# A change to a kernel

A Trainium2 kernel in Tile. Each change is traced through the code before it is run; then its result is given, and at the end why.

## The inputs

From the reference program:

~~~python
D_MODEL = 1024
BATCH = 1
SEQ = 1024
DEPTH = 1
D_MIX = D_MODEL
D_A = D_MIX // 2
D_B = D_MIX - D_A
HEAD_DIM = 64
N_GROUPS_A = D_A // HEAD_DIM
N_GROUPS_B = D_B // HEAD_DIM
K_SHORT = 3
K_CONFORMER = 31
K_FFN = 3
D_FF = 2816
D_IN = 3 * D_A + 2 * D_B
RMS_EPS = 1e-6
LN_EPS = 1e-5
kernel_name = "hybrid_shortconv_conformer_convffn_block"
_drawn_inputs = setup_inputs
def setup_inputs(seed: int = 0) -> dict:
    key = jax.random.key(seed)
    ks = jax.random.split(key, 16)
    f32 = jnp.float32
    def nrm(k, shape, scale):
        return jax.random.normal(k, shape, f32) * scale
    return {
        "x": jax.random.normal(ks[0], (BATCH, SEQ, D_MODEL), f32),
        "norm_mix_g": 1.0 + nrm(ks[1], (DEPTH, D_MODEL), 0.05),
        "w_in": nrm(ks[2], (DEPTH, D_MODEL, D_IN), D_MODEL ** -0.5),
        "conv_a_w": nrm(ks[3], (DEPTH, K_SHORT, D_A), K_SHORT ** -0.5),
        "conv_b_w": nrm(ks[4], (DEPTH, K_CONFORMER, D_B), K_CONFORMER ** -0.5),
        "conv_b_b": nrm(ks[5], (DEPTH, D_B), 0.02),
        "ln_b_g": 1.0 + nrm(ks[6], (DEPTH, D_B), 0.05),
        "ln_b_b": nrm(ks[7], (DEPTH, D_B), 0.02),
        "w_out": nrm(ks[8], (DEPTH, D_MIX, D_MODEL), D_MIX ** -0.5),
        "norm_ffn_g": 1.0 + nrm(ks[9], (DEPTH, D_MODEL), 0.05),
        "w_gate": nrm(ks[10], (DEPTH, D_MODEL, D_FF), D_MODEL ** -0.5),
        "w_up": nrm(ks[11], (DEPTH, D_MODEL, D_FF), D_MODEL ** -0.5),
        "conv_ffn_w": nrm(ks[12], (DEPTH, K_FFN, D_FF), K_FFN ** -0.5),
        "w_down": nrm(ks[13], (DEPTH, D_FF, D_MODEL), D_FF ** -0.5),
        "norm_final_g": 1.0 + nrm(ks[14], (D_MODEL,), 0.05),
    }
def setup_inputs(seed=0):
    import zlib
    import numpy as np
    out = dict(_drawn_inputs(seed))
    spreads = {}
    factors = {'conv_b_b': 4.19, 'ln_b_b': 7.642}
    for name, (base, spread) in spreads.items():
        noise = np.random.default_rng([zlib.crc32(name.encode()), seed]).standard_normal(out[name].shape)
        drawn = base * np.exp(spread * noise) if base else spread * noise
        out[name] = __import__('jax').numpy.asarray(drawn.astype(out[name].dtype))
    for name, factor in factors.items():
        out[name] = (out[name] * factor).astype(out[name].dtype)
    return out
~~~

## The kernel

This version passes the check below. Parts that the changes do not touch are left out, as marked.

~~~python
from contextlib import ExitStack
import concourse.bass as bass
import concourse.tile as tile
from concourse import mybir
from concourse._compat import with_exitstack
F32 = mybir.dt.float32
F32R = mybir.dt.float32r
AF = mybir.ActivationFunctionType
ALU = mybir.AluOpType
PSUM = bass.MemoryType.PSUM
P = 128
S = 1024
H = 512
D = 1024
KD = D // P
D_A = 512
NJ = D_A // P
NCT = 2560 // P
NF = 2816 // P
KC = 31
RMS_EPS = 1e-6
# ... lines 22 to 28 stand in the diff
WB, TB, NWU = 4, 5, 8
UW = S + 2 * UPAD
G_MIX, G_FFN, G_FIN = 0, 8, 16
W_A = 24
W_B = W_A + 3 * NJ
B_B = W_B + KC * NJ
LN_G = B_B + NJ
LN_B = LN_G + NJ
W_F = LN_B + NJ
NCONST = W_F + 3 * NF
@with_exitstack
def block_kernel(ctx: ExitStack, tc, xT, win01, win, wout, wgate, wup, wdown, consts, outT):
    nc = tc.nc
    def open_pool(name, bufs, side="left", **kw):
        return tc.alloc_tile_pool(name=name, bufs=bufs, side=side, reuse_waits="tile", **kw)
    cpool = open_pool("const", 1)
    apool = open_pool("arena", 1)
# ... lines 46 to 58 stand in the diff
    eps_r = cpool.tile([P, 1], F32, name="eps_r")
    eps_l = cpool.tile([P, 1], F32, name="eps_l")
    R = [apool.tile([P, 8, H], F32R, name=f"r{i}") for i in range(6)]
    u = ucp.tile([P, NJ * UW], F32, name="u")
    c = ucp.tile([P, NJ * S], F32, name="c")
    rr = rrp.tile([P, 2 * S], F32, name="rr")
    h1 = [(R[0], R[1]), (R[2], R[3])]
    yA = [R[4], R[5]]
    yB = [R[0], R[1]]
    xs = [c.rearrange("p (k t) -> p k t", t=H), u[:, : 8 * H].rearrange("p (k t) -> p k t", t=H)]
    ub = [u[:, i * UW : i * UW + S] for i in range(NJ)]
    cb = [c[:, i * S : i * S + S] for i in range(NJ)]
    xr = ub[:2] + cb + ub[2:]
    r1, rsq = rr[:, :S], rr[:, S:]
    r2 = r1
    def f32(ap):
        return ap.bitcast(F32)
    def pool(out, a, b, op):
        nc.gpsimd.tensor_tensor(out=out, in0=a, in1=b, op=op)
    def minus(eng, out, a, b):
        eng.tensor_tensor(out=out, in0=a, in1=b, op=ALU.subtract)
    def col(i):
        return cst[:, i : i + 1]
    def half(ap, h):
        return ap[h] if isinstance(ap, list) else ap[:, h * H : h * H + H]
    def scratch(name):
        return tmp.tile([P, S], F32, tag="t", name=name)
    def psum():
        return [ps.tile([P, H], F32, tag="mm", name="mm") for _ in range(2)]
    def urgent():
        return tc.high_priority(offset=3000)
    order = []
    for j in range(NJ):
        order += [("in", 16 + j), ("in", 12 + j)]
    for j in range(NJ):
        order += [("in", j), ("in", 8 + j), ("in", 4 + j)]
    N_IN = len(order)
    order += 2 * [("out", dt) for dt in range(KD)]
    N_OUT = len(order)
    def w_src(key):
        return (win if key[0] == "in" else wout)[key[1]]
    def hilo():
        return [wspl.tile([P, D], F32R, tag=t, name=t) for t in ("whi", "wlo")]
    def load_raw(p, tag, src, n=D):
        t = p.tile([P, n], F32, tag=tag, name=tag)
        nc.sync.dma_start(t, src)
        return t
    def split(y, hi, lo, lo_eng):
        nc.scalar.activation(hi, y, AF.Copy)
        minus(lo_eng, lo, y, f32(hi))
    prepped = {}
    def prep(idx):
        raw = load_raw(wraw, "raw", w_src(order[idx]))
        hi, lo = hilo()
        split(raw, hi, lo, nc.gpsimd if idx >= 6 else nc.vector)
        prepped[idx] = tuple(t.rearrange("p (k m) -> p k m", m=P) for t in (hi, lo))
    nprep = [0]
    def get(idx, ahead=2):
        while nprep[0] <= min(idx + ahead, len(order) - 1):
            prep(nprep[0])
            nprep[0] += 1
        return prepped[idx]
    def mm3(out, whi, wlo, hi, lo, first, last):
        nc.tensor.matmul(out, whi, hi, start=first, stop=False)
        nc.tensor.matmul(out, whi, lo, start=False, stop=False)
        nc.tensor.matmul(out, wlo, hi, start=False, stop=last)
    def mm_half(pt, w, acts, h):
        for k in range(KD):
            mm3(half(pt, h), w[0][:, k, :], w[1][:, k, :], *acts(h, k), k == 0, k == KD - 1)
    def mm_both(outs, ws, acts, hook=None):
        n = len(ws)
        for k, (wh, wl) in enumerate(ws):
            a = [acts(h, k) for h in range(2)]
            for w, z, s0, s1 in ((wh, 0, k == 0, False), (wh, 1, False, False), (wl, 0, False, k == n - 1)):
                for h in range(2):
                    nc.tensor.matmul(outs[h], w, a[h][z], start=s0, stop=s1)
            if hook:
                hook(k)
    def mm_tile(idx, acts, hook=None):
        whi, wlo = get(idx)
        pt = psum()
        mm_both(pt, [(whi[:, k, :], wlo[:, k, :]) for k in range(KD)], acts, hook)
        return pt
    def total_parts(a, eng):
        st = stp.tile([P, S], F32R, tag="st", name="st")
        hi, lo = st[:, :H], st[:, H:]
        nc.scalar.activation(hi, a, AF.Copy)
        minus(eng, lo, a, f32(hi))
        return hi, lo
    def total_of(hi, lo):
        m = psm.tile([P, H], F32, tag="sm", name="total")
# ... lines 150 to 152 left out
    def total(a, eng):
        return total_of(*total_parts(a, eng))
# ... lines 155 to 157 left out
    def a1(h, k):
# ... lines 159 to 163 left out
    nc.vector.memset(R[5][:, 0, :].bitcast(F32), 1.0)
    wu = psm.tile([P, H], F32, tag="sm", name="wu")
    for _ in range(NWU):
        nc.tensor.matmul(wu, ones_r, R[5][:, 0, :], start=True, stop=True)
    warm = cpool.tile([P, 1], F32, name="warm")
    nc.scalar.activation(warm, eps_r, AF.Sqrt)
    def load_h1(h, k):
        hi, lo = h1[h]
        x = xs[h][:, k, :]
        nc.scalar.activation(hi[:, k, :], x, AF.Copy, scale=col(G_MIX + k))
        nc.vector.scalar_tensor_tensor(lo[:, k, :], x, col(G_MIX + k), f32(hi[:, k, :]), ALU.mult, ALU.subtract)
    acc1 = [accp.tile([P, H], F32, tag=f"acc{h}", name=f"acc1{h}") for h in range(2)]
    def sq_h1(h, k):
# ... lines 177 to 179 left out
        else:
            sq = scratch("sq")
            nc.scalar.activation(sq[:, :H], x, AF.Square)
            eng = nc.gpsimd if h == 0 or k < 3 else nc.vector
            eng.tensor_tensor(out=acc1[h], in0=acc1[h], in1=sq[:, :H], op=ALU.add)
    def stat_h1(h):
        r = half(r1, h)
        std = scratch("std")[:, :H]
        rstd(total(acc1[h], nc.vector), std, r, eps_r, D)
        pool(half(rsq, h), r, r, ALU.mult)
    w01 = []
    for i in range(2):
        w01.append([wspl.tile([P, D], F32R, tag=t, name=f"{t}{i}").rearrange("p (k m) -> p k m", m=P) for t in ("whi", "wlo")])
    nprep[0] = 2
    raw01 = rr.rearrange("p (k i m) -> p k i m", i=2, m=P)
    def load_w01(a, b):
        nc.scalar.dma_start(raw01[:, a:b], win01[:, a:b])
    def split_w01(a, b):
        for i, (hi, lo) in enumerate(w01):
# ... lines 199 to 213 left out
    with tc.manual_schedule(engines={nc.tensor.engine}):
        for h in range(2):
            for k in range(KD):
# ... lines 217 to 221 left out
                for wz, xz in ((0, 0), (0, 1), (1, 0)):
                    for pt, w in zip((pg, pv), w01):
                        nc.tensor.matmul(pt[h], w[wz][:, k, :], a1(h, k)[xz], start=k + wz + xz == 0, stop=k == KD - 1 and wz == 1)
                sq_h1(h, k)
                if h == 1 and k == 3:
                    with urgent():
                        stat_h1(0)
        def late_stat(k):
            if k == 5:
                with urgent():
                    stat_h1(1)
        pg1 = mm_tile(2, a1, late_stat)
    def uj(j, a, n):
        return u[:, j * UW + a : j * UW + a + n]
    def b_tile(j, pg, pv):
        t = scratch(f"g{j}")
        with urgent():
            for h in range(2):
                g, r = half(t, h), half(r1, h)
# ... lines 241 to 244 left out
    for j in range(NJ):
        nc.gpsimd.memset(uj(j, 0, UPAD), 0.0)
        nc.gpsimd.memset(uj(j, UPAD + S, UPAD), 0.0)
    def conv_b(j, h, dve=True):
        fin = half(cb[j], h)
        acc = psm.tile([P, H], F32, tag="sm", name="cv") if dve else fin
        for k in range(KC):
            src = uj(j, UPAD + h * H + k - KC // 2, H)
            w = col(W_B + j * KC + k)
            if k == 0:
                nc.scalar.activation(acc, src, AF.Identity, scale=w, bias=col(B_B + j))
            elif not dve:
                t = accp.tile([P, H], F32, tag=f"acc{k % 2}", name="tap")
                nc.scalar.activation(t, src, AF.Copy, scale=w)
                pool(acc, acc, t, ALU.add)
            else:
                nc.vector.scalar_tensor_tensor(fin if k == KC - 1 else acc, src, w, acc, ALU.mult, ALU.add)
# ... lines 262 to 266 left out
                if next(g, 0) == 0:
                    gens.remove(g)
    def late():
        return tc.high_priority(offset=-LATE)
    LATE = 1200
    for j in range(NJ):
        if j:
            pg = pg1 if j == 1 else mm_tile(2 * j, a1)
            pv = mm_tile(2 * j + 1, a1)
        b_tile(j, pg, pv)
        with late():
            if j == 0:
                run(conv_b(0, 0), conv_b(0, 1))
            if j == 2:
                run(conv_b(1, 0), conv_b(2, 0))
            if j == 3:
                run(conv_b(3, 0), conv_b(2, 1))
                run(conv_b(3, 1))
            if j == 1:
                run(conv_b(1, 1, False))
    for j in range(NJ):
        base = 2 * NJ + 3 * j
        ph = mm_tile(base, a1)
        m = scratch(f"m{j}")
        y = scratch(f"y{j}")
        with urgent():
            for h in range(2):
                nc.scalar.activation(half(m, h), ph[h], AF.Copy)
        pc = mm_tile(base + 1, a1)
        with urgent():
            for h in range(2):
                nc.vector.tensor_tensor(out=half(m, h), in0=pc[h], in1=half(m, h), op=ALU.mult)
            pool(m, m, rsq, ALU.mult)
            nc.scalar.activation(y, m, AF.Copy, scale=col(W_A + 3 * j + 1))
            nc.vector.scalar_tensor_tensor(y[:, 1:], m[:, : S - 1], col(W_A + 3 * j), y[:, 1:], ALU.mult, ALU.add)
            nc.vector.scalar_tensor_tensor(y[:, : S - 1], m[:, 1:], col(W_A + 3 * j + 2), y[:, : S - 1], ALU.mult, ALU.add)
            pool(y, y, r1, ALU.mult)
        pb = mm_tile(base + 2, a1)
        with urgent():
            for h in range(2):
                nc.vector.tensor_tensor(out=half(y, h), in0=pb[h], in1=half(y, h), op=ALU.mult)
                split(half(y, h), yA[h][:, j, :], yA[h][:, NJ + j, :], nc.gpsimd)
    def layernorm(h):
        cc = [half(cb[j], h) for j in range(NJ)]
        s, std = half(ub[2 * h], 0), half(ub[2 * h], 1)
        q, r = half(ub[2 * h + 1], 0), half(ub[2 * h + 1], 1)
        nc.vector.tensor_tensor(out=s, in0=cc[0], in1=cc[1], op=ALU.add)
        nc.vector.tensor_tensor(out=s, in0=s, in1=cc[2], op=ALU.add)
        nc.vector.tensor_tensor(out=s, in0=s, in1=cc[3], op=ALU.add)
        m = total(s, nc.vector)
        for j in range(NJ):
            nc.vector.scalar_tensor_tensor(cc[j], m, -1.0 / D_A, cc[j], ALU.mult, ALU.add)
            nc.scalar.activation(q if j == 0 else s, cc[j], AF.Square)
            if j:
                nc.vector.tensor_tensor(out=q, in0=q, in1=s, op=ALU.add)
        rstd(total(q, nc.vector), std, r, eps_l, D_A)
        for j in range(NJ):
            nc.vector.tensor_tensor(out=cc[j], in0=cc[j], in1=r, op=ALU.mult)
            nc.scalar.activation(cc[j], cc[j], AF.Silu, scale=col(LN_G + j), bias=col(LN_B + j))
            split(cc[j], yB[h][:, j, :], yB[h][:, NJ + j, :], nc.vector)
    def y_of(h, k):
        t, j = (yA, k) if k < NJ else (yB, k - NJ)
        return t[h][:, j, :], t[h][:, NJ + j, :]
    def out_mm(pt, e, w, h, ks):
        for k in ks:
            mm3(half(pt, e), w[0][:, k, :], w[1][:, k, :], *y_of(h, k), k == 0, k == KD - 1)
    x2d = dpool.tile([KD, P, S], F32, name="x2d")
    yd = {o: dpool.tile([P, NCH * PPC, H], F32, name=f"yd{o}") for o in OPS}
    ytail = dpool.tile([NTAIL, P, S], F32, name="ytail")
    def out_done(pt, dt, h, acc):
        x = half(xr[dt], h)
        with urgent():
            nc.vector.tensor_tensor(out=x, in0=half(pt, dt % 2), in1=x, op=ALU.add)
        nc.sync.dma_start(x2d[dt, :, h * H : h * H + H], x)
        if dt == 0:
            nc.scalar.activation(acc, x, AF.Square)
        else:
            sq = scratch("sq")
            nc.scalar.activation(sq[:, :H], x, AF.Square)
            if h == 0:
# ... lines 347 to 353 stand in the diff
        for d in ds:
            nc.vector.scalar_tensor_tensor(blk(d, h), blk(d, h), col(G_FFN + d), half(r2, h), ALU.mult, ALU.mult)
    def to_op(o, d0, h):
        for i in range(4):
            split(blk(d0 + i, h), xop[o][:, i, :], xop[o][:, 4 + i, :], nc.vector)
    def diff(d0, d1, dst, eng):
        for i in range(4):
            (da, ha), (db, hb), (dd, hd) = d0, d1, dst
            eng.tensor_tensor(out=blk(dd + i, hd), in0=blk(da + i, ha), in1=blk(db + i, hb), op=ALU.subtract)
    def stat_r2(h, acc):
        std = scratch("std")[:, :H]
        rstd(total(acc, nc.vector), std, half(r2, h), eps_r, D)
    HEAD = 4
    accs2 = [accp.tile([P, H], F32, tag=f"acc{h}", name=f"acc2{h}") for h in range(2)]
    for h in range(2):
        pts, ws = {}, {}
        def start(dt):
            ws[dt] = get(N_IN + 8 * h + dt, 0 if h == 0 and dt < HEAD else 2)
            if dt % 2 == 0:
                pts[dt // 2] = psum()
        head = HEAD if h == 0 else 0
        for dt in range(head):
            start(dt)
            out_mm(pts[dt // 2], dt % 2, ws[dt], h, range(NJ - 1))
        if h == 0:
            with urgent():
                layernorm(0)
            layernorm(1)
        for dt in range(KD):
            nc.sync.dma_start(half(xr[dt], h), xT[h, :, dt])
            if dt >= head:
                start(dt)
            out_mm(pts[dt // 2], dt % 2, ws[dt], h, range(NJ - 1 if dt < head else 0, KD))
            out_done(pts[dt // 2], dt, h, accs2[h])
            if h == 1 and dt == 1:
                stat_r2(0, accs2[0])
                norm_x(0, range(KD))
                to_op("B11", 0, 0)
                to_op("B21", 4, 0)
    def g_job(f):
        raw = load_raw(wraw, "raw", wgate[f])
        hl = hilo()
# ... lines 396 to 458 stand in the diff
                x = self.x(o, k)
                for wz, xz in ((0, 0), (0, 1), (1, 0)):
# ... lines 461 to 508 stand in the diff
    def ff_done(f, g, v):
        cc = tt()
        w = W_F + 3 * f
        nc.scalar.activation(cc, g, AF.Copy, scale=col(w + 1))
        nc.vector.scalar_tensor_tensor(cc[:, 1:], g[:, : S - 1], col(w), cc[:, 1:], ALU.mult, ALU.add)
        nc.vector.scalar_tensor_tensor(cc[:, : S - 1], g[:, 1:], col(w + 2), cc[:, : S - 1], ALU.mult, ALU.add)
        nc.scalar.activation(cc, cc, AF.Silu)
        nc.vector.tensor_tensor(out=cc, in0=v, in1=cc, op=ALU.mult)
        if f >= NF - NTAIL:
            nc.sync.dma_start(ytail[f - (NF - NTAIL)], cc)
            return
        ys[f] = cc
        if f % 2 == 0:
            return
        ye, yo, t12, t34 = ys.pop(f - 1), ys.pop(f), tt(), tt()
        pool(half(t12, 0), half(ye, 1), half(ye, 0), ALU.subtract)
        pool(half(t12, 1), half(yo, 1), half(t12, 0), ALU.subtract)
        pool(half(t34, 0), half(yo, 1), half(ye, 1), ALU.subtract)
# ... lines 527 to 587 stand in the diff
        for e in range(2):
            nc.sync.dma_start(
# ... lines 590 to 658 stand in the diff
            tw[d] = parts(sl, 0, NTAIL)
# ... lines 660 to 672 stand in the diff
    def scale(d, h):
        x = half(xf[d], h)
        nc.scalar.activation(x, x, AF.Copy, scale=col(G_FIN + d))
    def done(b, d, h):
        x = half(xf[d], h)
        nc.vector.tensor_tensor(out=x, in0=b, in1=x, op=ALU.add)
        sq = scr("sq")[:, :H] if d else accs[h]
        nc.scalar.activation(sq, x, AF.Square)
        if d:
            nc.vector.tensor_tensor(out=accs[h], in0=accs[h], in1=sq, op=ALU.add)
    def fin(d, h, a, b, eng):
        x = xf[d][:, h * H + a : h * H + b]
        eng.tensor_tensor(out=x, in0=x, in1=rf[:, h * H + a : h * H + b], op=ALU.mult)
# ... lines 686 to 697 stand in the diff
            b = bank("y")
            tail_mm(b, d, 1)
            if d == 1:
                m0 = total3(*hp)
            done(b, d, 1)
            scale(d, 1)
            if d == 0:
                hp = total3_parts(accs[0])
            if d == 1:
                std = scr("std")[:, :H]
                nc.scalar.activation(std, m0, AF.Sqrt, bias=eps_r, scale=1.0 / D)
            if d == 2:
                nc.vector.reciprocal(rf[:, :H], std)
                for dd in range(KD):
                    fin(dd, 0, 0, H, nc.gpsimd)
                    if dd % 2:
                        store(dd // 2, 0, 0, H)
        last = bank("y")
        tail_mm(last, KD - 1, 1)
        x = half(xf[KD - 1], 1)
        sq, std = scr("sq")[:, :H], scr("std")[:, :H]
        ms = []
        for a, b in PIECES:
            nc.vector.tensor_tensor(out=x[:, a:b], in0=last[:, a:b], in1=x[:, a:b], op=ALU.add)
            nc.vector.tensor_tensor(out=sq[:, a:b], in0=x[:, a:b], in1=x[:, a:b], op=ALU.mult)
            m = bank("total")
            nc.tensor.matmul(m[:, a:b], ones, accs[1][:, a:b], start=True, stop=False)
            nc.tensor.matmul(m[:, a:b], ones, sq[:, a:b], start=False, stop=True)
            ms.append(m)
        for (a, b), m in zip(PIECES, ms):
            nc.scalar.activation(std[:, a:b], m[:, a:b], AF.Sqrt, bias=eps_r, scale=1.0 / D)
            if a == 0:
                scale(KD - 1, 1)
            nc.vector.reciprocal(rf[:, H + a : H + b], std[:, a:b])
            for d0, eng in ((0, nc.vector), (4, nc.gpsimd)):
                for d in range(d0, d0 + 4):
# ... lines 734 to 740 stand in the diff
    import concourse.bacc as bacc
    from concourse.bass_utils import run_bass_kernel_spmd
    a = {k: np.asarray(v) for k, v in inputs.items()}
    def cols(w, n):
        return w.reshape(KD, P, n, P).transpose(2, 1, 0, 3).reshape(n, P, D)
    def per(v, n):
        return v.reshape(n, P).T
    def taps(w, n):
        return w.reshape(-1, n, P).transpose(2, 1, 0).reshape(P, -1)
    win = cols(a["w_in"][0], NCT)
    arrays = {
        "xT": a["x"][0].T.reshape(KD, P, 2, H).transpose(2, 1, 0, 3),
        "win01": win[[16, 12]].reshape(2, P, KD, P).transpose(1, 2, 0, 3),
        "win": win,
        "wout": cols(a["w_out"][0], KD),
        "wgate": cols(a["w_gate"][0], NF),
        "wup": cols(a["w_up"][0], NF),
        "wdown": a["w_down"][0].reshape(NF, P, KD, P).transpose(2, 1, 0, 3),
        "consts": np.concatenate(
            [
                per(a["norm_mix_g"][0], KD),
                per(a["norm_ffn_g"][0], KD),
                per(a["norm_final_g"], KD),
                taps(a["conv_a_w"][0], NJ),
                taps(a["conv_b_w"][0], NJ),
                per(a["conv_b_b"][0], NJ),
                per(a["ln_b_g"][0], NJ),
                per(a["ln_b_b"][0], NJ),
                taps(a["conv_ffn_w"][0], NF),
            ],
            axis=1,
        ),
    }
    arrays = {k: np.ascontiguousarray(v) for k, v in arrays.items()}
    nc = bacc.Bacc("TRN2", target_bir_lowering=False, num_devices=1)
    args = [nc.dram_tensor(k, v.shape, F32, kind="ExternalInput").ap() for k, v in arrays.items()]
    out = nc.dram_tensor("outT", (KD, P, S), F32, kind="ExternalOutput").ap()
    with tile.TileContext(nc, schedule_with_timeline_sim=True) as tc:
        block_kernel(tc, *args, out)
    r = run_bass_kernel_spmd(nc, [arrays], core_ids=[0])
    y = r.results[0]["outT"].reshape(D, S).T
    return np.ascontiguousarray(y)[None]
~~~

## The check

Each version is built for the chip and then run in the instruction-level simulator with its race detector on. The run must end, and the outputs must be finite and agree with the reference within bounds. A version can fail by a data race, a semaphore race, a deadlock, NaN or inf, wrong values, a read of memory that it has not written, or a refusal by the build. The simulator fills memory that was never written with NaN and refuses most reads of bytes that still belong to an earlier tile. Tile gives a tile its slot at its first write; tiles of one tag take their slots in the order in which the code first writes them, while other ready work may be reordered; a deadlock over slots is found when the kernel is built. The race detector takes semaphore waits and drains, with what follows from them, as order. Queue order serves between TensorE's matmuls and transposes, except in the row-tile case below; on another engine it does not order a compute instruction's write after an earlier compute instruction's read, whatever the distance. It also counts as data races, when nothing orders them, two engines on one PSUM bank and 32-partition quadrant, reads included; two matmuls from different row tiles of one tiling mode into one bank and quadrant; and two Pool instructions in which different Q7 cores both read or both write the same 16 partitions, the cores being counted from each operand's start partition. A wait on an engine's compute instruction covers its earlier compute instructions. Most reads of SBUF or PSUM bytes last written under another tensor's name are refused, padding included.

## Change 1, to the kernel above

~~~diff
--- before.py
+++ after.py
@@ -22,7 +22,7 @@
 LN_EPS = 1e-5
 NCH, PPC = 3, 3
 NTAIL = NF - 2 * NCH * PPC
-NHEAD = 3
+NHEAD = 4
 UPAD = 16
 PIECES = [(0, 192), (192, 384), (384, 512)]
 OPS = ("B11", "B21", "T1", "T2", "T4", "T3", "B22")
@@ -46,13 +46,13 @@
     wraw = open_pool("wraw", 2)
     wspl = open_pool("wspl", WB)
     dpool = tc.alloc_tile_pool(name="dram", bufs=1, space=bass.MemoryType.DRAM)
+    ps = open_pool("ps", 6, space=PSUM)
+    psm = open_pool("psm", 2, space=PSUM)
     ucp = open_pool("uc", 1, side="right")
+    rrp = open_pool("rr", 1, side="right")
     tmp = open_pool("tmp", TB)
     accp = open_pool("accp", 1)
     stp = open_pool("stp", 1)
-    rrp = open_pool("rr", 1)
-    ps = open_pool("ps", 6, space=PSUM)
-    psm = open_pool("psm", 2, space=PSUM)
     cst = cpool.tile([P, NCONST], F32, name="cst")
     ones = cpool.tile([P, P], F32, name="ones")
     ones_r = cpool.tile([P, P], F32R, name="ones_r")
@@ -347,7 +347,7 @@
                 pool(acc, acc, sq[:, :H], ALU.add)
             else:
                 nc.vector.tensor_tensor(out=acc, in0=acc, in1=sq[:, :H], op=ALU.add)
-    xop = {"B11": R[2], "B21": R[3], "T1": R[0], "T2": R[4], "T4": R[1], "T3": R[5]}
+    xop = {"B11": R[2], "B21": R[3], "T1": R[0], "T4": R[4], "T3": R[1], "B22": R[5]}
     def blk(d, h):
         return half(xr[d], h)
     def norm_x(h, ds):
@@ -396,63 +396,45 @@
         split(raw, *hl, nc.vector)
         return raw, hl
     gj = {f: g_job(f) for f in range(NHEAD)}
-    with urgent():
-        stat_r2(1, accs2[1])
-        norm_x(1, range(4))
-        diff((0, 1), (0, 0), (0, 0), nc.vector)
-        to_op("T1", 0, 0)
-        norm_x(1, range(4, KD))
-    for p in (psm, ps, rrp, stp, accp, tmp):
-        p.release()
-    pf = open_pool("pf", 8, space=PSUM)
-    xo6 = open_pool("xo6", 1)
-    wsum = open_pool("wsum", 2)
-    rup = open_pool("rup", 1)
-    cpy = open_pool("cpy", 2)
-    xop["B22"] = xo6.tile([P, 8, H], F32R, name="xb22")
-    with urgent():
-        diff((4, 1), (0, 0), (0, 0), nc.vector)
-        to_op("T2", 0, 0)
-        diff((0, 0), (4, 0), (4, 0), nc.gpsimd)
-        diff((4, 1), (0, 1), (0, 1), nc.gpsimd)
-        to_op("T4", 4, 0)
-        to_op("T3", 0, 1)
-        to_op("B22", 4, 1)
-    ucp.release()
-    tp = open_pool("t", 6, side="right")
-    a22p = open_pool("a22", 2, side="right")
     def parts(hl, a, n):
         return [t[:, a : a + n * P].rearrange("p (k m) -> p k m", m=P) for t in hl]
     def g_parts(hl, n):
         return {"A11": parts(hl, 0, n), "A12": parts(hl, n * P, n)}
-    def s_job(n, g, v, sums, apool22):
-        w = n * P
-        s12 = sums.tile([P, 2 * w], F32, tag="s", name="s12")
-        s34 = sums.tile([P, 2 * w], F32, tag="s", name="s34")
-        pool(s12[:, :w], v[:, :w], v[:, w : 2 * w], ALU.add)
-        pool(s12[:, w:], s12[:, :w], g[:, :w], ALU.subtract)
-        pool(s34[:, :w], g[:, :w], v[:, :w], ALU.subtract)
-        pool(s34[:, w:], g[:, w : 2 * w], s12[:, w:], ALU.subtract)
-        h12 = [t[:, : 2 * w] for t in hilo()]
-        split(s12, *h12, nc.vector)
-        h22 = [apool22.tile([P, w], F32R, tag=t, name=t) for t in ("ahi", "alo")]
-        split(v[:, w : 2 * w], *h22, nc.vector)
-        h34 = [t[:, : 2 * w] for t in hilo()]
-        split(s34, *h34, nc.vector)
-        return {
-            "S1": parts(h12, 0, n), "S2": parts(h12, w, n), "S3": parts(h34, 0, n), "S4": parts(h34, w, n),
-            "A22": parts(h22, 0, n),
-        }
+    class Sums:
+        def __init__(self, n, eng=None):
+            self.n, self.w, self.eng = n, n * P, eng or nc.gpsimd
+        def sum_of(self, a, b, op):
+            t = wsum.tile([P, H], F32, tag="s", name="s")[:, : self.w]
+            self.eng.tensor_tensor(out=t, in0=a, in1=b, op=op)
+            return t
+        def first(self, g, v):
+            w, h12 = self.w, hilo()
+            s1 = self.sum_of(v[:, :w], v[:, w : 2 * w], ALU.add)
+            self.s2 = self.sum_of(s1, g[:, :w], ALU.subtract)
+            for i, s in enumerate((s1, self.s2)):
+                split(s, *[t[:, i * w : i * w + w] for t in h12], nc.vector)
+            return {"S1": parts(h12, 0, self.n), "S2": parts(h12, w, self.n)}
+        def second(self, g, v, pool22=None):
+            w = self.w
+            h22 = [pool22.tile([P, H], F32R, tag=t, name=t) for t in ("ahi", "alo")] if pool22 else hilo()
+            split(v[:, w : 2 * w], *[t[:, :w] for t in h22], nc.vector)
+            h34 = hilo()
+            s4 = self.sum_of(g[:, w : 2 * w], self.s2, ALU.subtract)
+            s3 = self.sum_of(g[:, :w], v[:, :w], ALU.subtract)
+            for i, s in enumerate((s3, s4)):
+                split(s, *[t[:, i * w : i * w + w] for t in h34], nc.vector)
+            return {"A22": parts(h22, 0, self.n), "S3": parts(h34, 0, self.n), "S4": parts(h34, w, self.n)}
     def bank(name):
-        return pf.tile([P, H], F32, tag="b", name=name)
-    def copy_of(b, name, p):
-        t = p.tile([P, H], F32, tag="c", name=name)
+        return ps.tile([P, H], F32, tag="mm", name=name)
+    def bank2(name):
+        return psm.tile([P, H], F32, tag="sm", name=name)
+    def copy_of(b, name):
+        t = cpy.tile([P, H], F32, tag="c", name=name)
         nc.scalar.activation(t, b, AF.Copy)
         return t
     class Pair:
-        def __init__(self, n, x, emit, done, cp):
-            self.n, self.x, self.emit, self.done, self.cp = n, x, emit, done, cp
-            self.w = {}
+        def __init__(self, n, x):
+            self.n, self.x, self.w = n, x, {}
         def mul(self, out, s, o, first=True):
             w, n = self.w[s], self.n
             for k in range(n):
@@ -461,48 +443,40 @@
                     nc.tensor.matmul(
                         out, w[wz][:, k, :], x[xz], start=first and k + wz + xz == 0,
                         stop=k == n - 1 and wz == 1, skip_group_check=not first)
-        def m1(self):
+        def m1(self, copy=True):
             self.a = bank("a")
             self.mul(self.a, "A11", "B11")
+            if copy:
+                with urgent():
+                    self.after1()
+        def m2(self):
+            self.b = bank2("b")
+            self.mul(self.b, "A12", "B21")
             with urgent():
-                self.a0 = copy_of(self.a, "a0", self.cp)
-        def m2(self):
-            b = bank("b")
-            self.mul(b, "A12", "B21")
-            with urgent():
-                self.emit(0, 0, self.a0, b, ALU.add)
+                self.after2()
         def m5(self):
             self.c = bank("c")
             self.mul(self.c, "S1", "T1")
-        def rest(self):
+            with urgent():
+                self.after5()
+        def m6(self):
             self.mul(self.a, "S2", "T2", False)
             with urgent():
-                self.a1 = copy_of(self.a, "a1", self.cp)
-            d = bank("d")
-            self.mul(d, "A22", "T4")
+                self.after6()
+        def m4(self):
+            self.d = bank2("d")
+            self.mul(self.d, "A22", "T4")
+            with urgent():
+                self.after4()
+        def m7(self):
             self.mul(self.a, "S3", "T3", False)
             with urgent():
-                a2 = copy_of(self.a, "a2", self.cp)
-                self.emit(1, 1, a2, self.c, ALU.add)
-                self.emit(1, 0, a2, d, ALU.subtract)
+                self.after7()
         def m3(self):
             self.mul(self.c, "S4", "B22", False)
             with urgent():
-                self.emit(0, 1, self.a1, self.c, ALU.add)
+                self.after3()
             self.done()
-    pending = []
-    def flush():
-        if pending:
-            pending.pop().m3()
-    def step(p, begun=False):
-        if not begun:
-            p.m1()
-        flush()
-        if not begun:
-            p.m2()
-            p.m5()
-        p.rest()
-        pending.append(p)
     ys = {}
     def tt():
         return tp.tile([P, S], F32, tag="t", name="t")
@@ -527,61 +501,148 @@
         pool(half(t34, 1), half(t12, 1), half(yo, 0), ALU.subtract)
         for o, t, h in (("B11", ye, 0), ("B21", yo, 0), ("T1", t12, 0), ("T2", t12, 1), ("T3", t34, 0), ("T4", t34, 1), ("B22", yo, 1)):
             nc.sync.dma_start(yd[o][:, f // 2, :], half(t, h))
-    def ff_pair(f):
-        gv = {}
-        def emit(m, h, a, b, op):
-            if m not in gv:
-                gv[m] = tt()
-            nc.vector.tensor_tensor(out=half(gv[m], h), in0=a, in1=b, op=op)
-        p = Pair(4, lambda o, k: (xop[o][:, k, :], xop[o][:, 4 + k, :]), emit, lambda: ff_done(f, gv[0], gv[1]), cpy)
-        return p
-    def ff_sums(f, raw=None):
-        if raw is None:
-            raw = load_raw(wraw, "raw", wgate[f])
-        return s_job(4, raw, load_raw(rup, "up", wup[f]), wsum, a22p)
-    fp = [ff_pair(f) for f in range(NF)]
+    class Ffn(Pair):
+        def __init__(self, f):
+            super().__init__(4, lambda o, k: (xop[o][:, k, :], xop[o][:, 4 + k, :]))
+            self.f, self.g, self.v, self.held = f, None, None, f < NHEAD
+        def add(self, out, a, b, op=ALU.add):
+            nc.vector.tensor_tensor(out=out, in0=a, in1=b, op=op)
+        def after1(self):
+            self.a0 = copy_of(self.a, "a0")
+        def after2(self):
+            if self.held:
+                self.add(self.a0, self.a0, self.b)
+            else:
+                self.g = tt()
+                self.add(half(self.g, 0), self.a0, self.b)
+        def after5(self):
+            pass
+        def after6(self):
+            self.a1 = copy_of(self.a, "a1")
+        def after4(self):
+            pass
+        def after7(self):
+            a2 = copy_of(self.a, "a2")
+            self.v = tt()
+            self.add(half(self.v, 1), a2, self.c)
+            self.add(half(self.v, 0), a2, self.d, ALU.subtract)
+            if self.held:
+                self.g = tt()
+                nc.scalar.activation(half(self.g, 0), self.a0, AF.Copy)
+        def after3(self):
+            self.add(half(self.g, 1), self.a1, self.c)
+        def done(self):
+            ff_done(self.f, self.g, self.v)
+    fp = [Ffn(f) for f in range(NF)]
     for f in range(NHEAD):
         fp[f].w.update(g_parts(gj[f][1], 4))
+    def raw_g(f):
+        return load_raw(wraw, "raw", wgate[f])
+    def raw_u(f):
+        return load_raw(rup, "up", wup[f])
+    def ff_sums(f, raw):
+        up, s = raw_u(f), Sums(4)
+        fp[f].w.update(s.first(raw, up))
+        fp[f].w.update(s.second(raw, up, a22p))
     def ff_prep(f):
         raw, hl = g_job(f)
         fp[f].w.update(g_parts(hl, 4))
-        fp[f].w.update(ff_sums(f, raw))
-    for f in range(NHEAD):
-        fp[f].m1()
-        fp[f].m2()
-    for f in range(2):
-        fp[f].w.update(ff_sums(f))
-        fp[f].m5()
+        ff_sums(f, raw)
+    V = nc.vector
+    both = {nc.tensor.engine, V.engine}
+    with tc.manual_schedule(engines=both):
+        fp[0].m1(copy=False)
+        with urgent():
+            stat_r2(1, accs2[1])
+            norm_x(1, range(4))
+            diff((0, 1), (0, 0), (0, 0), V)
+            to_op("T1", 0, 0)
+    for p in (stp, accp, tmp):
+        p.release()
+    wsum = open_pool("wsum", 3)
+    rup = open_pool("rup", 1)
+    cpy = open_pool("cpy", 5)
+    with tc.manual_schedule(engines=both):
+        with urgent():
+            fp[0].after1()
+        fp[0].m2()
+        fp[1].m1()
+        fp[1].m2()
+        sums = [Sums(4, V), Sums(4, V)]
+        rg = [raw_g(0), raw_g(1)]
+        for f in range(2):
+            fp[f].w.update(sums[f].first(rg[f], raw_u(f)))
+        with urgent():
+            norm_x(1, range(4, KD))
+            diff((4, 1), (0, 0), (0, 0), V)
+    rrp.release()
+    xo6 = open_pool("xo6", 1)
+    xop["T2"] = xo6.tile([P, 8, H], F32R, name="xt2")
+    with tc.manual_schedule(engines=both):
+        with urgent():
+            to_op("T2", 0, 0)
+        for f in range(2, NHEAD):
+            fp[f].m1()
+            fp[f].m2()
+        for f in range(2):
+            fp[f].m5()
+        fp[0].w.update(sums[0].second(rg[0], raw_u(0)))
+        with urgent():
+            diff((0, 0), (4, 0), (4, 0), V)
+            to_op("T4", 4, 0)
+            diff((4, 1), (0, 1), (0, 1), V)
+            to_op("T3", 0, 1)
+        fp[0].m6()
+        fp[1].m6()
+        fp[0].m4()
+        fp[1].w.update(sums[1].second(rg[1], raw_u(1)))
+        with urgent():
+            to_op("B22", 4, 1)
+    ucp.release()
+    a22p = open_pool("a22", 2, side="right")
+    tp = open_pool("t", 6, side="right")
     with tc.manual_schedule(engines={nc.tensor.engine}):
-        for f in range(NF):
-            if f == 1:
-                fp[2].w.update(ff_sums(2))
-            if f + 1 < NF and f + 1 >= NHEAD:
-                ff_prep(f + 1)
-            if f == 2:
-                flush()
-                fp[f].m5()
-            step(fp[f], f < NHEAD)
-        flush()
-    for p in (a22p, tp, cpy, rup, wsum, xo6):
-        p.release()
+        ff_sums(2, raw_g(2))
+        fp[0].m7()
+        fp[1].m4()
+        fp[0].m3()
+        fp[1].m7()
+        for f in range(2, NF):
+            p = fp[f]
+            if f + 1 < NF:
+                if f + 1 < NHEAD:
+                    ff_sums(f + 1, raw_g(f + 1))
+                else:
+                    ff_prep(f + 1)
+            if f < NHEAD:
+                p.m5()
+                fp[f - 1].m3()
+            else:
+                p.m1()
+                fp[f - 1].m3()
+                p.m2()
+                p.m5()
+            p.m6()
+            p.m4()
+            p.m7()
+        fp[-1].m3()
+    xo6.release()
+    tp.release()
     xrp = open_pool("xr", 1, side="right")
     xd = [xrp.tile([P, 2, S], F32, name=f"xd{i}") for i in range(4)]
-    dsum = open_pool("dsum", 2)
-    d22 = open_pool("d22", 2)
-    dcp = open_pool("dcp", 3)
-    ysp = open_pool("ys", 2)
-    drp = open_pool("drp", 1)
+    ysp = open_pool("ys", 4)
     W3 = PPC * P
     rblocks = [R[i][:, j, :] for i in (2, 3, 0, 4, 1, 5) for j in range(8)]
     def xblock(o, k, z):
         return rblocks[OPS.index(o) * 2 * PPC + z * PPC + k]
+    def stage(src):
+        t = ysp.tile([P, H], F32, tag="ys", name="ys")
+        nc.sync.dma_start(t, src)
+        return t
     def load_ops(ch, ops):
         for o in ops:
-            t = ysp.tile([P, PPC, H], F32, tag="ys", name="ys")
-            nc.sync.dma_start(t, yd[o][:, ch * PPC : ch * PPC + PPC, :])
             for k in range(PPC):
-                split(t[:, k, :], xblock(o, k, 0), xblock(o, k, 1), nc.vector)
+                split(stage(yd[o][:, ch * PPC + k, :]), xblock(o, k, 0), xblock(o, k, 1), nc.vector)
     def load_d(p, tag, d, ch):
         t = p.tile([P, 2 * W3], F32, tag=tag, name=tag)
         f0 = 2 * PPC * ch
@@ -590,69 +651,85 @@
                 t[:, e * W3 : e * W3 + W3].rearrange("p (f m) -> p f m", m=P),
                 wdown[d, :, f0 : f0 + 2 * PPC].rearrange("p (f e) m -> p e f m", e=2)[:, e])
         return t
-    def down_prep(ch, dp):
-        raw = load_d(wraw, "raw", 2 * dp, ch)
-        hl = [t[:, : 2 * W3] for t in hilo()]
-        split(raw, *hl, nc.vector)
-        w = g_parts(hl, PPC)
-        w.update(s_job(PPC, raw, load_d(drp, "dr", 2 * dp + 1, ch), dsum, d22))
-        return w
-    def down_pair(dp, w):
-        def emit(m, h, a, b, op):
-            x = half(xd[dp][:, m, :], h)
-            pool(x, x, a, ALU.add)
-            nc.vector.tensor_tensor(out=x, in0=x, in1=b, op=op)
-        p = Pair(PPC, lambda o, k: (xblock(o, k, 0), xblock(o, k, 1)), emit, lambda: None, dcp)
-        p.w = w
-        return p
-    steps = [(ch, dp) for ch in range(NCH) for dp in range(4)]
+    class Down(Pair):
+        def __init__(self, ch, dp):
+            super().__init__(PPC, lambda o, k: (xblock(o, k, 0), xblock(o, k, 1)))
+            self.ch, self.dp = ch, dp
+        def prep1(self):
+            self.raw = load_d(wraw, "raw", 2 * self.dp, self.ch)
+            hl = [t[:, : 2 * W3] for t in hilo()]
+            split(self.raw, *hl, nc.vector)
+            self.w.update(g_parts(hl, PPC))
+        def prep2(self):
+            v, s = load_d(rup, "up", 2 * self.dp + 1, self.ch), Sums(PPC)
+            self.w.update(s.first(self.raw, v))
+            self.w.update(s.second(self.raw, v, a22p))
+        def out(self, m, h):
+            return half(xd[self.dp][:, m, :], h)
+        def add(self, m, h, b, op=ALU.add):
+            nc.vector.tensor_tensor(out=self.out(m, h), in0=self.out(m, h), in1=b, op=op)
+        def add_copy(self, m, h, t):
+            pool(self.out(m, h), self.out(m, h), t, ALU.add)
+        def after1(self):
+            self.add_copy(0, 0, copy_of(self.a, "a0"))
+        def after2(self):
+            self.add(0, 0, self.b)
+        def after5(self):
+            self.add(1, 1, self.c)
+        def after6(self):
+            self.add(0, 1, self.a)
+        def after4(self):
+            self.add(1, 0, self.d, ALU.subtract)
+        def after7(self):
+            a2 = copy_of(self.a, "a2")
+            self.add_copy(1, 1, a2)
+            self.add_copy(1, 0, a2)
+        def after3(self):
+            self.add(0, 1, self.c)
+        def done(self):
+            pass
+    couples = [[Down(ch, 2 * i + e) for e in range(2)] for ch in range(NCH) for i in range(2)]
+    def down_prep(i):
+        for p in couples[i]:
+            p.prep1()
+        for p in couples[i]:
+            p.prep2()
     with tc.manual_schedule(engines={nc.tensor.engine}):
         load_ops(0, OPS)
-        dw = {steps[0]: down_prep(*steps[0])}
-        for i, (ch, dp) in enumerate(steps):
+        down_prep(0)
+        for i, pair in enumerate(couples):
+            ch = pair[0].ch
             if ch == 0:
-                for e in range(2):
-                    nc.sync.dma_start(xd[dp][:, e, :], x2d[2 * dp + e])
-            if i + 1 < len(steps):
-                dw[steps[i + 1]] = down_prep(*steps[i + 1])
-            p = down_pair(dp, dw[ch, dp])
-            p.m1()
-            flush()
-            if dp == 0 and ch:
+                for p in pair:
+                    for e in range(2):
+                        nc.sync.dma_start(xd[p.dp][:, e, :], x2d[2 * p.dp + e])
+            for p in pair:
+                p.m1()
+            if i:
+                for p in couples[i - 1]:
+                    p.m3()
+            if ch and i % 2 == 0:
                 load_ops(ch, OPS[-1:])
-            p.m2()
-            p.m5()
-            p.rest()
-            pending.append(p)
-            if dp == 3 and ch + 1 < NCH:
+            if i + 1 < len(couples):
+                down_prep(i + 1)
+            for step in ("m2", "m5", "m6", "m4", "m7"):
+                for p in pair:
+                    getattr(p, step)()
+            if i % 2 and ch + 1 < NCH:
                 load_ops(ch + 1, OPS[:-1])
-        flush()
-    for p in (drp, ysp, dcp, d22, dsum):
-        p.release()
-    tq = open_pool("tq", 4)
-    acc3 = open_pool("acc3", 1)
-    st3 = open_pool("st3", 1)
-    yst = open_pool("yst", 2)
-    xf = [xd[d // 2][:, d % 2, :] for d in range(KD)]
-    rf = acc3.tile([P, S], F32, name="rf")
     free = rblocks[42:] + rblocks[:10]
     def yblock(h, i, z):
         return free[h * 8 + 2 * i + z]
-    for h in range(2):
+    def load_tail(h):
         for i in range(NTAIL):
-            t = yst.tile([P, H], F32, tag="y", name="y")
-            nc.sync.dma_start(t, ytail[i, :, h * H : h * H + H])
-            split(t, yblock(h, i, 0), yblock(h, i, 1), nc.vector)
-    def scr(name):
-        return tq.tile([P, S], F32, tag="t", name=name)
+            split(stage(ytail[i, :, h * H : h * H + H]), yblock(h, i, 0), yblock(h, i, 1), nc.vector)
     tw = {}
     def tail_prep(dp):
+        hl = hilo()
         for e in range(2):
             d = 2 * dp + e
             raw = wraw.tile([P, NTAIL * P], F32, tag="raw", name="rawt")
             nc.sync.dma_start(raw.rearrange("p (f m) -> p f m", m=P), wdown[d, :, NF - NTAIL :])
-            if e == 0:
-                hl = hilo()
             a = e * NTAIL * P
             sl = [t[:, a : a + NTAIL * P] for t in hl]
             split(raw, *sl, nc.vector)
@@ -660,13 +737,32 @@
     def tail_mm(b, d, h):
         for i in range(NTAIL):
             mm3(b, tw[d][0][:, i, :], tw[d][1][:, i, :], yblock(h, i, 0), yblock(h, i, 1), i == 0, i == NTAIL - 1)
+    load_tail(0)
+    tail_prep(0)
+    b0 = []
+    with tc.manual_schedule(engines={nc.tensor.engine}):
+        for d in range(2):
+            b0.append(bank("y"))
+            tail_mm(b0[d], d, 0)
+        for p in couples[-1]:
+            p.m3()
+    load_tail(1)
+    for p in (ysp, cpy, rup, wsum):
+        p.release()
+    tq = open_pool("tq", 4)
+    acc3 = open_pool("acc3", 1)
+    st3 = open_pool("st3", 1)
+    xf = [xd[d // 2][:, d % 2, :] for d in range(KD)]
+    rf = acc3.tile([P, S], F32, name="rf")
+    def scr(name):
+        return tq.tile([P, S], F32, tag="t", name=name)
     accs = [acc3.tile([P, H], F32, name=f"acc3{h}") for h in range(2)]
     def total3_parts(a):
         st = st3.tile([P, S], F32R, tag="st", name="st")
         split(a, st[:, :H], st[:, H:], nc.vector)
         return st[:, :H], st[:, H:]
     def total3(hi, lo):
-        m = bank("total")
+        m = bank2("total")
         nc.tensor.matmul(m, ones_r, hi, start=True, stop=False)
         nc.tensor.matmul(m, ones_r, lo, start=False, stop=True)
         return m
@@ -686,12 +782,14 @@
     def store(dp, h, a, b):
         src = xd[dp][:, :, h * H + a : h * H + b]
         nc.sync.dma_start(outT[2 * dp : 2 * dp + 2, :, h * H + a : h * H + b].rearrange("k p t -> p k t"), src)
-    for dp in range(4):
-        tail_prep(dp)
-        for d in (2 * dp, 2 * dp + 1):
-            b = bank("y")
-            tail_mm(b, d, 0)
-            done(b, d, 0)
+    with tc.manual_schedule(engines={nc.tensor.engine}):
+        for d in range(KD):
+            if d >= 2:
+                if d % 2 == 0:
+                    tail_prep(d // 2)
+                b0.append(bank("y"))
+                tail_mm(b0[d], d, 0)
+            done(b0[d], d, 0)
             scale(d, 0)
     with tc.manual_schedule(engines={e.engine for e in (nc.tensor, nc.vector, nc.scalar, nc.gpsimd)}):
         for d in range(KD - 1):
@@ -734,7 +832,7 @@
                     fin(d, 1, a, b, eng)
                 for dp in (d0 // 2, d0 // 2 + 1):
                     store(dp, 1, a, b)
-    for p in (yst, st3, acc3, tq, xrp, pf, dpool, wspl, wraw, apool, cpool):
+    for p in (st3, acc3, tq, xrp, a22p, psm, ps, dpool, wspl, wraw, apool, cpool):
         p.release()
 def kernel(**inputs):
     import numpy as np
~~~

### Trace

1. The hunks, in order.
- `NHEAD` goes from 3 to 4: four `g_job` calls, tags `raw` (2 slots) and `whi`/`wlo` (`WB` = 4).
- The pools are reordered. `rr` moves to the right side; `ps` (6 banks) and `psm` (2 banks) stay open, and `pf` is removed.
- `xop`: T4 in R[4], T3 in R[1], B22 in R[5], T2 in `xo6`.
- `Sums` replaces `s_job`: `wsum` has 3 slots of [P,H], and A22 comes from `hilo()` when no `pool22` is given.
- `Pair` splits into m1 to m7; b and d come from `bank2` (`psm`).
- The FFN head is rewritten under `manual_schedule` on TensorE and VectorE; `cpy` has 5 slots, `rup` 1.
- The down phase works in couples, with `ysp` at 4 slots and `cpy`, `rup`, `wsum`, `a22p` reused.
- The tail starts early with `b0`; the releases change.

2. SBUF space, KiB per partition. Constant on the left: R 6×16 = 96, `wraw` 8, `wspl` 4×2×4 = 32, constants about 2: 138.
- First phase: `tmp` 20, `accp` 4, `stp` 4, `u` 4×1056×4 B = 16.5, `c` 16, `rr` 8. Total 206.5, the same set as before in another order.
- Head: `wsum` 6, `rup` 4, `cpy` 10 = 20 replace 28. After `rrp.release()`, `xo6` adds 16. In bytes: constants 242×4 + 512 + 512 + three small tiles, about 2,100; R 98,304; 8,192; 32,768; 20,480; 16,384; `u` 16,896; `c` 16,384. Total about 211,500, under the limit of about 208 KiB.
- Down: 138 + 20 + `ysp` 8 + `a22` 8 + `xd` 32 = 206.
- Tail: 138 + 16 + 8 + 4 + 8 + 32 = 206.
Every phase fits. Releases follow stack order on both sides: `rr` before `uc`, `tp` before `xr` opens, `xo6` before `ys` opens.

3. `whi`/`wlo` slots in the head. Order of first writes: G0, G1, G2, G3, h12(0), h12(1), h22(0), h34(0), h22(1), h34(1), h12(2), h34(2), h12(3), h34(3). Does a tile wait on a reader queued behind it?
- h12(0) and h12(1) take G0 and G1, freed by `fp[0].m2()` and `fp[1].m2()`, both earlier.
- h22(0) and h34(0) take G2 and G3, freed by the `m2` calls of `range(2, NHEAD)`.
- h22(1) needs h12(0), last read by `fp[0].m6()`. h34(1) needs h12(1), last read by `fp[1].m6()`. Both stand before `sums[1].second`, and their VectorE inputs (T2's `lo`) are also earlier.
- h12(2) takes h22(0) after `fp[0].m4()`. h34(2) takes h34(0) after `fp[0].m3()`. h12(3) takes h22(1) after `fp[1].m4()`, before `fp[2].m5()`. h34(3) waits for `fp[1].m3()`.
- G4 takes h12(2) after `fp[2].m6()`; h12(4) follows `fp[2].m3()`; h34(4) takes h12(3) after `fp[3].m6()`. From f = 4, three tiles per step rotate, each first needed after its slot's last reader.
This chain closes.

4. `raw` slots. `g_job(2)` and `g_job(3)` reuse the two slots after the splits of 0 and 1. `rg[0]`, `rg[1]` hold them until `sums[f].second`; the next load, `raw_g(2)`, is written after both. `rup` is reloaded per call and each `up` is read only inside that call.

5. `wsum`, 3 slots. Writes: s1(0), s2(0), s1(1), s2(1), s4(0), s3(0), s4(1), s3(1). After `sums[1].first` the live tiles are s2(0) and s2(1), both kept as `self.s2`; s2(1) took the slot of s1(0), freed by its split. One slot is free. In `sums[0].second`, `s4 = self.sum_of(g[:, w : 2 * w], self.s2, ...)` takes it and is the last reader of s2(0), so s3 takes that slot. For pair 1, both splits of pair 0 have freed two slots. No wait points forward.

6. `cpy`, 5 slots. With `held`, `after2` adds into `a0` in place, and `a0` lives until `after7`. Writes: a0(0), a0(1), a0(2), a0(3), then a1(0) at `fp[0].m6()`: five live. Next comes `fp[1].m6()`, whose `after6` runs `self.a1 = copy_of(self.a, "a1")`: a sixth tile. Which tile can be freed first?
- a0(f) is last read in `after7` of f: `nc.scalar.activation(half(self.g, 0), self.a0, AF.Copy)`.
- a1(0) is last read in `after3` of pair 0, `self.add(half(self.g, 1), self.a1, self.c)`, after `fp[0].m3()`.

7. Can a0(0) be freed without a1(1)? Its last reader writes `self.g = tt()`. That tile has tag `t` and is first written after `self.v = tt()` of the same `after7`, in code order. `v` is first written by `self.add(half(self.v, 1), a2, self.c)`, which reads `a2 = copy_of(self.a, "a2")`. That a2(0) has tag `c` and stands seventh in code order, behind a1(1). So a1(1) needs a slot, the slot needs g(0) written, g(0) follows v(0), v(0) needs a2(0), and a2(0) follows a1(1): a cycle. The same holds for a0(1), a0(2), a0(3), whose `g` tiles come later still under tag `t`.

8. Can a1(0) be freed instead? Its reader writes `half(self.g, 1)` of g(0). Even if that counted as the first write of g(0), g(0) still stands behind v(0) under tag `t`. Also `fp[0].m3()` writes bank c, which `after7` reads earlier in the code in `self.add(half(self.v, 1), a2, self.c)`, so m3 waits for that read, and that read needs a2(0). The exit is shut twice. Should the order between v(0) and g(0) be loose, freeing a0(0) gives a1(1) a slot, but a2(0) then needs another. Freeing a0(1) likewise would need g(1) written ahead of v(0), against the tag order of first writes. The demand at `fp[0].m7()` is a0×4, a1×2, a2: seven tiles against five slots. This is a slot deadlock on every schedule.

9. PSUM, for completeness. `mm` holds a0 to a3 and c0, c1: six banks. c2 at `fp[2].m5()` takes a(0), freed after m7 of pair 0. `sm`: b and d share the two slots with `total`; d0 and d1 can be live together. Accumulating with `first=False` goes onto the same tile whose bits its own `start` set. This part closes.

10. Operands. T4 into R[4] and B22 into R[5] overwrite `yA`, T3 into R[1] overwrites `yB[1]`; all are same-tile writes after the out-projection reads, tracked by Tile. T2 is computed by `diff((4, 1), (0, 0), (0, 0), V)` before `to_op("T2", 0, 0)`, and T4 reads block (0,0) afterwards, as before. Each VectorE add has one PSUM input; `add_copy` on GpSimd uses SBUF only. `rstd` is among the lines left out.

11. Down phase, briefly. Outputs: (0,0) gets M1 + M2; (0,1) gets a after m6 plus c after m3; (1,1) gets c after m5 plus a2; (1,0) gets a2 − d. These match the old `emit` calls. `hilo()` demand in `down_prep`: G, G, h12, h34, h12, h34 for four slots. h12 of the second pair waits for `m2` of the first, h34 for the second's `m2`; the next G waits for `m6`. h12 of the next couple needs a slot while two h34 live until m3, which precedes `m5`. This appears to pass and is not reached.

12. Weighing. Space fits narrowly, so a refusal for room is the lesser risk. The `cpy` cycle of steps 6 to 8 rests on printed lines and on the order of first writes within a tag, and holds on every schedule. The forecast is a deadlock over slots, found when the kernel is built.

Verdict before the run: it deadlocks (chance of passing: 4 in 100).

### Result

The version deadlocked.

~~~text
DeadlockException: Deadlock detected!
Tile a1_2829 (needed by I-2830, InstActivation from kernel.py::433) is waiting for a slot of tag 'c' of pool 'cpy' (bufs=5); all of that tag's slots are held by a0_2582, a0_2611, a0_2692, a0_2721, a1_2815.
Tile up_3101 (needed by I-3102, InstDMACopy from kernel.py::104) is waiting for a slot of tag 'up' (without tag= or offset=, a tile's tag is its name) of pool 'rup' (bufs=1); all of that tag's slots are held by up_2978.
Tile raw_3205 (needed by I-3206, InstDMACopy from kernel.py::104) is waiting for a slot of tag 'raw' (without tag= or offset=, a tile's tag is its name) of pool 'wraw' (bufs=2); all of that tag's slots are held by raw_2976, raw_3095.
Tile whi_2980 (needed by I-2986, InstActivation from kernel.py::107) is waiting for a slot of tag 'whi' (without tag= or offset=, a tile's tag is its name) of pool 'wspl' (bufs=4); all of that tag's slots are held by whi_2769, whi_2850, whi_2882, whi_2896.
Tile s_2998 (needed by I-2999, InstTensorTensor from kernel.py::408) is waiting for a slot of tag 's' (without tag= or offset=, a tile's tag is its name) of pool 'wsum' (bufs=3); all of that tag's slots are held by s_2982, s_2984, s_2996.
If the tiles on a line above must be live at the same time, raise bufs= for their tag or give some of them another tag.
  line 876, in kernel: with tile.TileContext(nc, schedule_with_timeline_sim=True) as tc:
~~~

## Trying a fix

Steps 6 to 8 found this fault. `a1_2829` is the sixth `c` tile. The holders `a0_2582`, `a0_2611`, `a0_2692` and `a0_2721` are a0(0) to a0(3), and `a1_2815` is a1(0). The waits on `up`, `raw`, `whi` and `s` follow from it.

~~~diff
--- before.py
+++ after.py
@@ -519,5 +519,6 @@
             pass
         def after6(self):
-            self.a1 = copy_of(self.a, "a1")
+            if not self.held:
+                self.a1 = copy_of(self.a, "a1")
         def after4(self):
             pass
@@ -527,7 +528,12 @@
             self.add(half(self.v, 1), a2, self.c)
             self.add(half(self.v, 0), a2, self.d, ALU.subtract)
+        def m7(self):
             if self.held:
-                self.g = tt()
-                nc.scalar.activation(half(self.g, 0), self.a0, AF.Copy)
+                with urgent():
+                    self.g = tt()
+                    self.a1 = half(self.g, 1)
+                    nc.scalar.activation(self.a1, self.a, AF.Copy)
+                    nc.scalar.activation(half(self.g, 0), self.a0, AF.Copy)
+            super().m7()
         def after3(self):
             self.add(half(self.g, 1), self.a1, self.c)
~~~

A held pair leaves its a1 value in bank `a` until `m7`, then copies it straight into `half(self.g, 1)`. `cpy` then needs four a0 and one a2, which is its five slots, and a0(0) is freed before a2(0). No space is added; `g` now precedes `v`, within six `t` slots. The `whi` chain closes once `fp[0].m3()` can run. The main risk is a fault in the down phase or tail, which were never reached. Chance of passing: 66 in 100.

The patched version passed the check.

The run confirms that five `cpy` slots suffice once a held a1 stays in its bank until `m7`, and the check found no second fault in the down phase or tail; the patched version was not run on a chip. The try's count of four a0 and one a2 is one too high as a need: a0(0) is copied out before a2(0) is written, so in the head no more than four `c` tiles have to be live at once. The patch cures the fault and keeps the change. Its cost is that the a1 copy of a held pair moves from `m6` to `m7` and writes a `t` tile, so a held `m7` now also waits for a `t` slot. It waited for the a1 copy before the patch too, since it adds into the bank that the copy reads. Neither hunk was run alone.

## Why change 1 failed

The deciding rule is Tile's, as the check states it: a slot is given at the first write, and tiles of one tag are first written in code order. A later copy therefore cannot overtake the one that waits. Before the change, `rest()` ran one pair at a time, and `m2` read `a0` at once through `emit`, so the 2 slots of `cpy` were enough.

On a chip. The build stops while the instructions are being ordered, so no program exists and nothing reaches a chip.

The trace in hindsight. The forecast was right, and by the real cause; steps 6 to 8 hold. Step 2's "242×4" is false: `NCONST` is 172 + 66 = 238, a difference of 16 bytes that changes nothing. Step 3 is false in the placement "h34(2) takes h34(0) after `fp[0].m3()`", and so in that of h12(3), which rests on it. Counting tiles and instructions from the printed code, `whi_2769` is h34(0), `whi_2850` is h34(1), `whi_2882` is h12(2), `whi_2896` is h34(2) and the waiting `whi_2980` is h12(3). The message lists h34(0) and h34(2) as held together, so h34(2) took another slot and h12(3) was left waiting, where step 3 gave it the slot of h22(1). That opens no second cycle, as the pass shows. Step 2's small constants ended in an estimate, and step 10 left `rstd` unseen. The patched version, with the same pools, settles the space doubt and step 11's "appears to pass"; it was run in the simulator only.

To carry over. When a change lengthens the life of tiles under one tag or moves a step earlier, list that tag's tiles in code order and count the live ones at each first write against `bufs`. Where the count is exceeded, check whether the last reader of every holder depends on the waiting tile or a later one of the same tag, be it through data, through an engine's queue or through the order of another tag's first writes. One holder that can be freed without them lets the waiting tile in, and the count is then repeated at the next tile.
